# A change to a kernel

A Trainium2 kernel in raw Bass. Each change is traced through the code before it is run; then its result is given, and at the end why.

## The inputs

From the reference program:

~~~python
D_MODEL = 1024
BATCH = 1
SEQ = 1024
DEPTH = 1
CHUNK = 64
D_MIX = D_MODEL
M_HEADS = 4
M_WIDTH = D_MIX // 2
M_HEAD_DIM = M_WIDTH // M_HEADS
CONV_K = 4
A_HEAD_DIM = 64
A_WIDTH = D_MIX - M_WIDTH
A_HEADS = A_WIDTH // A_HEAD_DIM
A_KV_HEADS = 2
A_GROUPS = A_HEADS // A_KV_HEADS
WINDOW = 128
W_CHUNKS = WINDOW // CHUNK
REL_BUCKETS = 32
REL_MAX_DIST = 128
N_GROUPS = 4
EXPERTS_PER_GROUP = 4
N_EXPERTS = N_GROUPS * EXPERTS_PER_GROUP
TOP_K_INNER = 2
D_EXPERT = 512
RMS_EPS = 1e-6
PROJ_SIZES = (M_WIDTH, M_WIDTH, M_WIDTH, M_WIDTH, M_HEADS, M_HEADS,
              A_WIDTH, A_KV_HEADS * A_HEAD_DIM, A_KV_HEADS * A_HEAD_DIM)
PROJ_WIDTH = sum(PROJ_SIZES)
F_GATE_OFFSET = 4 * M_WIDTH + M_HEADS
kernel_name = "hymba_mlstm_swa_sink_hier_moe"
_drawn_inputs = setup_inputs
def setup_inputs(seed: int = 0) -> dict:
    key = jax.random.key(seed)
    ks = jax.random.split(key, 20)
    f32 = jnp.float32
    nrm = lambda k, shape, sc: jax.random.normal(k, shape, f32) * sc
    b_in = nrm(ks[2], (DEPTH, PROJ_WIDTH), 0.02)
    b_in = b_in.at[:, F_GATE_OFFSET:F_GATE_OFFSET + M_HEADS].add(jnp.linspace(3.0, 6.0, M_HEADS))
    return {
        "x": nrm(ks[0], (BATCH, SEQ, D_MODEL), 1.0),
        "norm_mix": 1.0 + nrm(ks[1], (DEPTH, D_MODEL), 0.02),
        "w_in": nrm(ks[3], (DEPTH, D_MODEL, PROJ_WIDTH), D_MODEL ** -0.5),
        "b_in": b_in,
        "conv_qk": nrm(ks[4], (DEPTH, CONV_K, 2 * M_WIDTH), CONV_K ** -0.5),
        "mlstm_norm": 1.0 + nrm(ks[5], (DEPTH, M_WIDTH), 0.02),
        "sinks": nrm(ks[6], (DEPTH, A_HEADS), 0.5),
        "rel_bias": nrm(ks[7], (REL_BUCKETS, A_HEADS), 0.5),
        "w_out": nrm(ks[8], (DEPTH, D_MIX, D_MODEL), D_MIX ** -0.5),
        "norm_ffn": 1.0 + nrm(ks[9], (DEPTH, D_MODEL), 0.02),
        "w_grp": nrm(ks[10], (DEPTH, D_MODEL, N_GROUPS), D_MODEL ** -0.5),
        "b_grp": nrm(ks[11], (DEPTH, N_GROUPS), 0.01),
        "w_er": nrm(ks[12], (DEPTH, D_MODEL, N_EXPERTS), D_MODEL ** -0.5),
        "b_er": nrm(ks[13], (DEPTH, N_EXPERTS), 0.01),
        "w_gate": nrm(ks[14], (DEPTH, N_EXPERTS, D_MODEL, D_EXPERT), D_MODEL ** -0.5),
        "w_up": nrm(ks[15], (DEPTH, N_EXPERTS, D_MODEL, D_EXPERT), D_MODEL ** -0.5),
        "w_down": nrm(ks[16], (DEPTH, N_EXPERTS, D_EXPERT, D_MODEL), D_EXPERT ** -0.5),
        "norm_final": 1.0 + nrm(ks[17], (D_MODEL,), 0.02),
    }
def setup_inputs(seed=0):
    import zlib
    import numpy as np
    out = dict(_drawn_inputs(seed))
    spreads = {}
    factors = {'mlstm_norm': 3.302,
     'sinks': 8.0,
     'b_grp': 15.47,
     'b_er': 20.486,
     'norm_final': 8.258,
     'norm_ffn': 3.346}
    for name, (base, spread) in spreads.items():
        noise = np.random.default_rng([zlib.crc32(name.encode()), seed]).standard_normal(out[name].shape)
        drawn = base * np.exp(spread * noise) if base else spread * noise
        out[name] = __import__('jax').numpy.asarray(drawn.astype(out[name].dtype))
    for name, factor in factors.items():
        out[name] = (out[name] * factor).astype(out[name].dtype)
    return out
~~~

## The kernel

This version passes the check below. Parts that the changes do not touch are left out, as marked.

~~~python
from contextlib import ExitStack
import numpy as np
import concourse.bass as bass
from concourse import mybir
P = 128
S = 1024
D = 1024
NT = S // P
KD = D // P
H = 4
QC = 64
NQ = S // QC
A_PAIRS = 4
NE = 16
F = 512
TG = 8
UNIT = 256
MAXU = 23
NU = 28
SPLITS = 3
EPS = 1e-6
BIG = 3.0e38
A_SCALE = 64 ** -0.5
M_SCALE = 0.25 * 128 ** -0.5
PROJ = 2824
C_MV, C_G, C_AQ, C_AK = 1024, 2048, 2056, 2568
CONST = {}
# ... lines 28 to 32 left out
NCONST = _at
def bucket(rel):
    n = abs(rel)
    large = 8 + sum(n * n >= 64 * 2 ** k for k in range(1, 8))
    return (16 if rel > 0 else 0) + (n if n < 8 else large)
def constants():
    c = np.zeros((P, NCONST), np.float32)
    def put(name, a):
        lo, hi = CONST[name]
        c[:a.shape[0], lo:lo + a.shape[1]] = a
# ... lines 43 to 46 left out
    put("iota", np.tile(r, (P, 1)))
# ... lines 48 to 53 left out
    put("u", np.tile(np.arange(NU), (P, 1)))
    put("u128", np.tile(UNIT * np.arange(NU) + P, (P, 1)))
    put("prio", np.tile([4.0, 3.0, 2.0, 1.0], (P, 1)))
    return c
def build(nc, x, norm_mix, w_in, b_in, conv_qk, mlstm_norm, sinks, rel_bias, w_out, norm_ffn,
          w_grp, b_grp, w_er, b_er, w_gate, w_up, w_down, norm_final, consts, out):
    fp32, f32r, i32 = mybir.dt.float32, mybir.dt.float32r, mybir.dt.int32
    ALU, ACT, AX = mybir.AluOpType, mybir.ActivationFunctionType, mybir.AxisListType
    KB = 1024
    x2d, out2d = x[0], out[0]
    w_in, b_in, w_out = w_in[0], b_in[0], w_out[0]
    bias_rows = nc.dram_tensor("bias_rows", [8, QC, 192], fp32, kind="Internal").ap()
    xn_dram = nc.dram_tensor("xn_dram", [S, D], fp32, kind="Internal").ap()
    vo_dram = nc.dram_tensor("vo_dram", [S, D], fp32, kind="Internal").ap()
    y_dram = nc.dram_tensor("y_dram", [MAXU * UNIT, D], fp32, kind="Internal").ap()
    ctx = ExitStack()
    with ctx:
        slab_bytes = 207 * KB + 512
        SLAB0 = -(-nc.sbuf_base // 64) * 64
        ctx.enter_context(nc.sbuf_tensor("slab", [P, slab_bytes // 4], fp32))
        top = [0]
        def region(nbytes):
            at = top[0]
            top[0] += -(-nbytes // 64) * 64
            assert top[0] <= slab_bytes, top[0]
            return at
        def at(name, offset, shape, dt=fp32):
            return nc.alloc_sbuf_tensor_at(name, shape, dt, offset=SLAB0 + offset)
        def small(name, shape, dt=fp32):
            n = 4
            for s in shape[1:]:
                n *= s
            return at(name, region(n), shape, dt)
# ... lines 87 to 89 left out
        nsink = small("nsink", [P, A_PAIRS])
# ... lines 91 to 109 left out
        VW = P + 1
        GATE = H * VW
        vm_at = region(4 * NT * (GATE + 512))
        VM = at("VM", vm_at, [P, NT, GATE + 512])
        V1 = VM[:, :, 0:GATE].rearrange("p t (h w) -> p t h w", w=VW)
        HNL = at("HNL", vm_at, [P, KD, S], f32r)
        hn_at = region(32 * KB)
        HNH = at("HNH", hn_at, [P, KD, S], f32r)
        hT = at("hT", hn_at, [P, H, S])
        xnb = at("xnb", hn_at + 16 * KB, [P, 2, D])
        xnT = at("xnT", hn_at + 24 * KB, [P, KD, P])
        sqx = at("sqx", hn_at + 28 * KB, [P, D])
        ring_at = region(32 * KB)
        WP = at("WP", ring_at, [P, 2, KD, 2, 256], f32r)
        wout = at("wout", ring_at, [P, KD, D])
        qk_at = region(32 * KB)
        XT = at("XT", qk_at, [P, NT, D])
        qT = at("qT", qk_at, [P, H, S])
        kT = at("kT", qk_at + 16 * KB, [P, H, S])
        rowI, rowF, rowB, rowM, rowA, rowX, rowR = (
            at(n, qk_at + 4 * KB * i, [H, S])
            for i, n in enumerate(("rowI", "rowF", "rowB", "rowM", "rowA", "rowX", "rowR")))
        aq_at = region(16 * KB)
        aqT = at("aqT", aq_at, [P, A_PAIRS, S])
        xs = at("xs", aq_at, [P, 2, D])
        nmb = at("nmb", aq_at + 8 * KB, [P, D])
        junk = at("junk", aq_at + 12 * KB, [P, D])
        akv_at = region(8704 + 8192)
        akb = at("akb", akv_at, [P, 2, QC + S])
        av = at("av", akv_at + 8704, [P, NT, P])
        avs = at("avs", akv_at + 8704 + 4096, [P, NT, P])
# ... lines 141 to 150 left out
        satt_at = region(4 * KB)
        satt = at("satt", satt_at, [P, A_PAIRS, P])
        pts = at("pts", satt_at + 2 * KB, [P, A_PAIRS, P])
        wgs = at("wgs", satt_at, [P, KD, 2, 64], f32r)
        biasT = small("biasT", [P, A_PAIRS, P])
        tb_at = region(4 * KB)
        tb = at("tb", tb_at, [P, D])
# ... lines 158 to 164 left out
        RAW = at("RAW", qk_at, [P, 6, 2048])
        e_at = [hn_at]
        def ebuf(name, shape, dt=fp32):
            n = 4
            for s in shape[1:]:
                n *= s
            o = e_at[0]
            e_at[0] += n
            return at(name, o, shape, dt)
        WH = ebuf("WH", [P, 3, 2048], f32r)
        WL = ebuf("WL", [P, 3, 2048], f32r)
        XG = ebuf("XG", [P, 2, D])
        SG = ebuf("SG", [P, 2, F])
        HB = ebuf("HB", [P, 2, F])
        assert e_at[0] <= qk_at
        e_at[0] = qk_at + 48 * KB
        XH = ebuf("XH", [P, 2, KD, UNIT], f32r)
        XL = ebuf("XL", [P, 2, KD, UNIT], f32r)
        HH = ebuf("HH", [P, 4, UNIT], f32r)
        HL = ebuf("HL", [P, 4, UNIT], f32r)
        YB = ebuf("YB", [P, 2, D])
        assert e_at[0] <= slab_bytes, e_at[0]
        d_at = [qk_at + 48 * KB]
        def dbuf(name, shape, dt=fp32):
            n = 4
            for s in shape[1:]:
                n *= s
            o = d_at[0]
            d_at[0] += n
            return at(name, o, shape, dt)
# ... lines 195 to 212 left out
        YG = at("YG", qk_at, [P, 4, 2, D])
        OUTB = at("OUTB", hn_at, [P, 2, D])
        fjunk = at("fjunk", hn_at + 8 * KB, [P, D])
        nfin = at("nfin", hn_at + 12 * KB, [P, D])
        PS = ctx.enter_context(nc.psum_tensor("PS", [P, 8, 512], fp32))
        def C(name, rows=P):
            lo, hi = CONST[name]
            return cst[0:rows, lo:hi]
        ident = C("ident")
        def semaphore(name):
            return ctx.enter_context(nc.semaphore(name))
        s_cst = semaphore("s_cst")
        s_nmb = semaphore("s_nmb")
        s_rows45 = semaphore("s_rows45")
        s_relt = semaphore("s_relt")
        s_bb = semaphore("s_bb")
        s_sink = semaphore("s_sink")
        s_mln = semaphore("s_mln")
        s_wg8 = semaphore("s_wg8")
        s_wr = semaphore("s_wr")
        s_wout = semaphore("s_wout")
        s_xr0 = semaphore("s_xr0")
        s_xr1 = semaphore("s_xr1")
        s_nfb = semaphore("s_nfb")
        s_nfin = semaphore("s_nfin")
        s_bias = semaphore("s_bias")
        s_biasT = semaphore("s_biasT")
        s_fill = semaphore("s_fill")
        s_xnst0 = semaphore("s_xnst0")
        s_xnst1 = semaphore("s_xnst1")
        s_yst = semaphore("s_yst")
        s_ones = semaphore("s_ones")
        s_pw = semaphore("s_pw")
        s_pre0 = semaphore("s_pre0")
        s_avz = semaphore("s_avz")
        s_cols_ps = semaphore("s_cols_ps")
        s_cols = semaphore("s_cols")
        s_rb_ps = semaphore("s_rb_ps")
        s_rb = semaphore("s_rb")
        s_dve = semaphore("s_dve")
        s_ssq = semaphore("s_ssq")
        s_var = semaphore("s_var")
        s_rstd = semaphore("s_rstd")
        s_xs = semaphore("s_xs")
        s_xhi = semaphore("s_xhi")
        s_wgz = semaphore("s_wgz")
        s_gb = semaphore("s_gb")
        s_wgh = semaphore("s_wgh")
        s_wgl = semaphore("s_wgl")
        s_phi = semaphore("s_phi")
        s_plo = semaphore("s_plo")
        s_job = semaphore("s_job")
        s_eva = semaphore("s_eva")
        s_evd = semaphore("s_evd")
        s_akdup = semaphore("s_akdup")
        s_avdup = semaphore("s_avdup")
        s_lf1 = semaphore("s_lf1")
        s_lf2 = semaphore("s_lf2")
        s_lf3 = semaphore("s_lf3")
        s_row = semaphore("s_row")
        s_colt = semaphore("s_colt")
        s_col = semaphore("s_col")
        s_cole = semaphore("s_cole")
        s_sc = semaphore("s_sc")
        s_att1 = semaphore("s_att1")
        s_exp = semaphore("s_exp")
        s_att2 = semaphore("s_att2")
        s_ptt = semaphore("s_ptt")
        s_pts = semaphore("s_pts")
        s_o = semaphore("s_o")
        s_oe = semaphore("s_oe")
        s_conv = semaphore("s_conv")
        s_tanh = semaphore("s_tanh")
        s_silu = semaphore("s_silu")
        s_mog = semaphore("s_mog")
        s_mb = semaphore("s_mb")
        s_st = semaphore("s_st")
        s_arg = semaphore("s_arg")
        s_e = semaphore("s_e")
        s_i = semaphore("s_i")
        s_kw = semaphore("s_kw")
        s_pt = semaphore("s_pt")
        s_qs = semaphore("s_qs")
        s_num = semaphore("s_num")
        s_sb = semaphore("s_sb")
        s_cu = semaphore("s_cu")
        s_sq = semaphore("s_sq")
        s_ms2 = semaphore("s_ms2")
        s_pow = semaphore("s_pow")
        s_comb = semaphore("s_comb")
        s_hh = semaphore("s_hh")
        s_ht = semaphore("s_ht")
        s_hte = semaphore("s_hte")
        s_wo = semaphore("s_wo")
        s_x2 = semaphore("s_x2")
        s_ss2 = semaphore("s_ss2")
        s_var2 = semaphore("s_var2")
        s_rs2 = semaphore("s_rs2")
        s_xn = semaphore("s_xn")
        s_rt = semaphore("s_rt")
        s_rte = semaphore("s_rte")
        s_rl = semaphore("s_rl")
        s_lg = semaphore("s_lg")
        s_d1 = semaphore("s_d1")
        s_d2 = semaphore("s_d2")
        s_mk = semaphore("s_mk")
        s_rk = semaphore("s_rk")
        s_oh = semaphore("s_oh")
        s_ix = semaphore("s_ix")
        s_tab = semaphore("s_tab")
        s_idx = semaphore("s_idx")
        s_whi = semaphore("s_whi")
        s_wlo = semaphore("s_wlo")
        s_wused = semaphore("s_wused")
        s_idxc = semaphore("s_idxc")
        s_gath = semaphore("s_gath")
        s_xt = semaphore("s_xt")
        s_xh = semaphore("s_xh")
        s_xl = semaphore("s_xl")
        s_th = semaphore("s_th")
        s_sil = semaphore("s_sil")
        s_hb = semaphore("s_hb")
        s_htt = semaphore("s_htt")
        s_hhi = semaphore("s_hhi")
        s_hlo = semaphore("s_hlo")
        s_dn1 = semaphore("s_dn1")
        s_ye = semaphore("s_ye")
        s_f1 = semaphore("s_f1")
        s_f2a = semaphore("s_f2a")
        s_fv = semaphore("s_fv")
        s_f3 = semaphore("s_f3")
        s_f4 = semaphore("s_f4")
        s_out0 = semaphore("s_out0")
        s_out1 = semaphore("s_out1")
        s_xin = [semaphore(f"s_xin{i}") for i in range(NT)]
        s_w = [semaphore(f"s_w{i}") for i in range(2)]
        s_vst = [semaphore(f"s_vst{i}") for i in range(4)]
        s_vm = [semaphore(f"s_vm{i}") for i in range(NT)]
        s_raw = [semaphore(f"s_raw{j}") for j in range(6)]
        s_yg = [semaphore(f"s_yg{j}") for j in range(4)]
        JOBS = [("x", i, h) for i in range(NT) for h in range(2)]
# ... lines 354 to 360 left out
        NJ = len(JOBS)
        def emptied_by_act(n):
            return JOBS[n][0] in ("ak", "aq", "mk", "mq")
        def emptied(n):
            act = emptied_by_act(n)
            return (s_eva if act else s_evd), sum(emptied_by_act(m) == act for m in range(n + 1))
        GROUPS = [C_AK, C_AQ, C_AQ + 256, 512, 768, 0, 256, C_MV, C_MV + 256, C_MV + 512, C_MV + 768]
        NG = len(GROUPS)
        GROUP_OF = {"ak": lambda a: 0, "av": lambda a: 0, "aq": lambda a: 1 + a // 2, "mk": lambda a: 3 + a // 2,
                    "mq": lambda a: 5 + a // 2, "mv": lambda a: 7 + a, "mo": lambda a: 9 + a}
        LAST_JOB = {}
# ... lines 372 to 375 left out
        def bcast(ap_1d, n):
            return bass.AP(ap_1d.tensor, ap_1d.offset, [[0, P], [1, n]])
        def head_ps(bank, h):
            if h < 3:
                return PS[:, bank, VW * h:VW * h + VW]
            return PS[:, 4, 0:VW] if bank == 1 else PS[:, 4, 256:256 + VW]
        num3 = PS[:, 1, 0:3 * VW].rearrange("p (h w) -> p h w", w=VW)
        def store_xn(sp, c):
            sp.wait_ge(s_xn, c + 1)
            sp.dma_start(xn_dram[c * P:(c + 1) * P, :], xnb[:, c % 2, :]).then_inc((s_xnst0, s_xnst1)[c % 2], 16)
        wg8_if = wg8[:, :, :].rearrange("p k (c b) -> p k c b", c=2)
        def gate_cols(part):
            return wgs[:, :, part, :].rearrange("p k (c b) -> p k c b", c=2)[:, :, :, 0:H]
        TURN = {1: (0, 1), 2: (0, 2), 3: (0, 3), 4: (1, 0), 5: (0, 4), 6: (0, 5), 7: (1, 1), 8: (1, 2), 9: (1, 3)}
        def load_group(sp, g):
            for h in range(2):
                if g >= 1:
                    sp.wait_ge(s_plo, 2 * g - 1 + h)
                sp.dma_start(wraw[:, h, :, :],
                             w_in_v[:, 4 * h:4 * h + 4, GROUPS[g]:GROUPS[g] + 256]).then_inc(s_w[h], 16)
        def group_hi(act, g):
            for h in range(2):
                act.wait_ge(s_w[h], 16 * g + 16)
                if g >= 2:
                    act.wait_ge(s_job, LAST_JOB[g - 2] + 1)
                nc.scalar.activation(WP[:, g % 2, 4 * h:4 * h + 4, 0, :], wraw[:, h, :, :], ACT.Copy).then_inc(s_phi, 1)
        def group_lo(dve, g):
            for h in range(2):
                dve.wait_ge(s_phi, 2 * g + h + 1)
                nc.vector.tensor_tensor(WP[:, g % 2, 4 * h:4 * h + 4, 1, :], wraw[:, h, :, :],
                                        WP[:, g % 2, 4 * h:4 * h + 4, 0, :].bitcast(fp32),
                                        ALU.subtract).then_inc(s_plo, 1)
        def split_after(n):
            return [g + 2 for g in range(NG - 2) if LAST_JOB[g] == n]
        def evac_x_hi(act, i):
            for n in (2 * i, 2 * i + 1):
                act.wait_ge(s_job, n + 1)
                k = 4 * (n % 2)
                nc.scalar.activation(HNH[:, k:k + 4, P * i:P * i + P],
                                     PS[:, n % 4, :].rearrange("p (a b) -> p a b", a=4), ACT.Copy).then_inc(s_xhi, 1)
        def store_vo(sp, m):
            if m < 8:
                sp.wait_ge(*emptied(SLOT0 + 16 + m))
            else:
                sp.wait_ge(s_mog, m - 7)
            off, i = 256 * (m // 4), m % 4
            sp.dma_start(vo_dram[2 * P * i:2 * P * i + 2 * P, off:off + 256].rearrange("(t p) n -> p t n", p=P),
                         vo[:, m % 4, :, :]).then_inc(s_vst[m % 4], 16)
        def router_evac(act, c, half):
            act.wait_ge(s_rt, 2 * c + half + 1)
            nc.scalar.activation(xnT[:, 4 * half:4 * half + 4, :], PS[:, 7, :].rearrange("p (a b) -> p a b", a=4),
                                 ACT.Copy).then_inc(s_rte, 1)
        block = ctx.enter_context(nc.Block())
        @block.sync
        def _(sp):
# ... lines 431 to 435 left out
            for g in range(NG):
                load_group(sp, g)
                if g == 0:
# ... lines 439 to 445 left out
                    with nc.allow_non_contiguous_dma(reason="8 biases"):
                        for r in range(2):
                            sp.dma_start(gbias[32 * r:32 * r + H, :], bass.AP(
                                b_in.tensor, b_in.offset + C_G + H * r, [[1, H], [1, 1]])).then_inc(s_gb, 16)
                if g == 1:
                    sp.wait_ge(s_rb, 1)
                    sp.dma_start(bias_rows, rbrow[:, :].unsqueeze(1).to_broadcast([8, QC, 192])).then_inc(s_bias, 16)
                    sp.wait_ge(s_bias, 16)
                    for h in range(2 * A_PAIRS):
                        src = bass.AP(bias_rows.tensor, h * QC * 192 + QC - 1, [[191, QC], [1, P]])
                        sp.dma_start(biasT[QC * (h % 2):QC * (h % 2) + QC, h // 2, :], src).then_inc(s_biasT, 16)
                if g == 2:
                    for t in range(2):
                        w = emptied(JOBS.index(("ak", 0, t)))
                        sp.wait_ge(*w)
                    sp.dma_start(akb[QC:P, 0, QC:], akb[0:QC, 0, QC:]).then_inc(s_akdup, 16)
                    sp.dma_start(akb[0:QC, 1, QC:], akb[QC:P, 1, QC:]).then_inc(s_akdup, 16)
                    sp.wait_ge(*emptied(JOBS.index(("av", 0, 3))))
                    sp.dma_start(avs[QC:P, :, :], av[0:QC, :, :]).then_inc(s_avdup, 16)
                    sp.dma_start(avs[0:QC, 1:, :], av[QC:P, 0:NT - 1, :]).then_inc(s_avdup, 16)
                if g >= 3:
                    if g == 3:
                        sp.wait_ge(s_ones, 1)
                    for u in range(g - 3, MAXU, NG - 3):
                        first = u * UNIT + (P if u < NE else 0)
                        rows = (u + 1) * UNIT - first
                        sp.dma_start(y_dram[first:first + rows, :].rearrange("(p r) (a n) -> p (r a) n", p=P, n=P),
# ... lines 473 to 502 left out
            def load_piece(j, e):
                w, k0 = pieces[j]
                nk, width = (4, F) if j < 4 else (2, D)
                src = w[0, bass.ds(e, 1), :, :].rearrange("e (k p) n -> p (e k) n", p=P)[:, k0:k0 + nk, :]
                sp.dma_start(RAW[:, j, :].rearrange("p (k n) -> p k n", n=width), src).then_inc(s_raw[j], 16)
            sp.wait_ge(s_num, NT)
            sp.wait_ge(s_kw, NT - 1)
# ... lines 510 to 523 left out
            with sp.Fori(0, MAXU) as u:
                with sp.If(u < n_units):
# ... lines 526 to 531 left out
                    sp.wait_ge(s_ye, 2 * u + 4)
                    second = sp.value_load(tab[0:1, bass.ds(u + NU, 1)], min_val=0, max_val=1)
                    with sp.If(second > 0):
                        sp.dma_start(y_dram[bass.ds(u * UNIT, UNIT), :].rearrange("(h p) n -> p h n", p=P),
                                     YB[:, :, :]).then_inc(s_yst, 16)
                    with sp.If(second < 1):
                        sp.dma_start(y_dram[bass.ds(u * UNIT, P), :], YB[:, 0, :]).then_inc(s_yst, 16)
            sp.wait_ge(s_yst, 16 * n_units + 16)
            for i in range(NT):
# ... lines 541 to 545 left out
        def _(pool):
# ... lines 547 to 553 left out
                nc.gpsimd.tensor_tensor(stat[:, 16 + i:17 + i], stat[:, 8 + i:9 + i], stat[:, 32:33],
                                        ALU.pow).then_inc(s_rstd, 1)
            with nc.allow_non_contiguous_dma(reason="8 sinks"):
                for h2 in range(2):
                    src = bass.AP(sinks.tensor, sinks.offset + h2, [[0, QC], [2, A_PAIRS]])
                    pool.dma_start(nsink[QC * h2:QC * h2 + QC, :], src).then_inc(s_sink, 16)
            pool.dma_start(mlnh[:, :], bcast(mlstm_norm, F)).then_inc(s_mln, 16)
            with nc.allow_non_contiguous_dma(reason="router weights of 4 and 16 columns"):
                pool.dma_start(wr[:, :, 0:4], w_grp[0].rearrange("(k p) n -> p k n", p=P)).then_inc(s_wr, 16)
# ... lines 563 to 580 left out
            def settle(col):
                nc.gpsimd.tensor_tensor(stat[:, col:col + 1], stat[:, 32:33], stat[:, 32:33], ALU.add)
            def gather_half(hf):
                nc.gpsimd.indirect_dma_start(
                    XG[:, hf, :], None, xn_dram, bass.IndirectOffsetOnAxis(ap=idxc[:, hf:hf + 1], axis=0)
                ).then_inc(s_gath, 16)
            def gather(u, n):
                nc.gpsimd.tensor_copy(idxc[:, :], idx[:, bass.ds(2 * u, 2)]).then_inc(s_idxc, 1)
                pool.wait_ge(s_idxc, n + 1)
                settle(41)
                gather_half(0)
# ... lines 592 to 609 left out
            for j in range(6):
                pool.wait_ge(s_raw[j], 16 * n_units + (32 if j == 0 else 16))
            pool.wait_ge(s_gath, 32 * n_units + 64)
            settle(42)
            pool.dma_start(nfin[:, :], bcast(norm_final, D)).then_inc(s_nfin, 16)
            def fetch(i):
                for r in range(2):
                    nc.gpsimd.indirect_dma_start(
                        YG[:, i % 4, r, :], None, y_dram, bass.IndirectOffsetOnAxis(ap=sli[:, i, r:r + 1], axis=0)
                    ).then_inc(s_yg[i % 4], 16)
# ... lines 620 to 633 left out
        def _(act):
            A = nc.scalar.activation
# ... lines 636 to 656 left out
            for t in range(2):
                n = JOBS.index(("ak", 0, t))
                act.wait_ge(s_job, n + 1)
                bank = PS[:, n % 4, :]
                A(akb[0:QC, 0, QC + 512 * t:QC + 512 * t + 512], bank[0:QC, :], ACT.Identity, bias=cols[0:QC, 44:45])
                A(akb[QC:P, 1, QC + 512 * t:QC + 512 * t + 512], bank[QC:P, :], ACT.Identity,
                  bias=cols[QC:P, 44:45]).then_inc(s_eva, 1)
            group_hi(act, 2)
            for p in range(A_PAIRS):
                for t in range(2):
                    n = JOBS.index(("aq", p, t))
                    act.wait_ge(s_job, n + 1)
                    A(aqT[:, p, 512 * t:512 * t + 512], PS[:, n % 4, :], ACT.Identity,
                      bias=cols[:, 40 + p:41 + p]).then_inc(s_eva, 1)
                    for g in split_after(n):
                        group_hi(act, g)
# ... lines 673 to 676 left out
            for j in range(33):
                n = SLOT0 + j
                if j < 32 and emptied_by_act(n):
                    kind, h, t = JOBS[n]
                    f = h if kind == "mq" else 4 + h
                    order = j // 2
                    if t == 0 and order >= 2:
# ... lines 684 to 686 left out
                    act.wait_ge(s_job, n + 1)
                    A(pre[:, order % 2, 3 + 512 * t:515 + 512 * t], PS[:, n % 4, :], ACT.Identity,
                      bias=cols[:, 32 + f:33 + f]).then_inc(s_eva, 1)
                for g in split_after(n):
                    group_hi(act, g)
                if j % 2 == 0:
                    c = j // 2
                    if c >= 1:
                        act.wait_ge(s_o, c)
                        A(aqT[:, :, QC * (c - 1):QC * c], PS[:, 7, 0:256].rearrange("p (a b) -> p a b", a=4),
                          ACT.Copy).then_inc(s_oe, 1)
                    if 1 <= c <= 8:
                        act.wait_ge(s_conv, c)
                        dst_ = (kT if c <= 4 else qT)[:, (c - 1) % 4, :]
                        A(tb[:, :], dst_, ACT.Tanh, scale=0.5).then_inc(s_tanh, 1)
                    if c < NQ:
                        act.wait_ge(s_att1, c + 1)
                        for p in range(A_PAIRS):
                            last = A(satt[:, p, :], satt[:, p, :], ACT.Exp, bias=smx[:, 1, p:p + 1],
                                     accum_out=smx[:, 2, p:p + 1])
                        A(smx[:, 4, :], smx[:, 3, :], ACT.Exp).then_inc(s_exp, 1)
                else:
                    c = j // 2
                    if c >= 1:
                        act.wait_ge(s_o, c)
                    act.wait_ge(s_ptt, c + 1)
                    A(pts[:, :, :], PS[:, 6, :].rearrange("p (a b) -> p a b", a=4), ACT.Copy).then_inc(s_pts, 1)
                if j >= 25:
                    m = j - 25
# ... lines 716 to 721 left out
            def weights(s):
                act.wait_ge(s_arg, s + 1)
                A(arg[:, :, :], arg[:, :, :], ACT.Exp).then_inc(s_e, 1)
                for h in range(H):
                    last = A(ibc[:, h, :], PS[:, 0, P * h:P * h + P], ACT.Exp, bias=rbc[:, h, s:s + 1])
                last.then_inc(s_i, 1)
# ... lines 728 to 749 left out
            def hi_piece(u, d):
                later, j = TURN[d] if d else (0, 0)
                act.wait_ge(s_raw[j], 16 * (u + later) + 16)
                act.wait_ge(s_wused, 6 * u + d + 1)
                A(WH[:, d % SPLITS, :], RAW[:, j, :], ACT.Copy).then_inc(s_whi, 1)
            def x_hi(u, g, par):
                act.wait_ge(s_xt, 4 * u + g + 1)
                A(XH[:, par, 2 * g:2 * g + 2, :], PS[:, 6 + g % 2, :].rearrange("p (a b) -> p a b", a=2),
                  ACT.Copy).then_inc(s_xh, 1)
            def hidden_hi(u, n, hf):
                act.wait_ge(s_htt, 2 * u + n + 1)
                A(HH[:, :, P * hf:P * hf + P], PS[:, 7 - hf, :].rearrange("p (a b) -> p a b", a=4),
                  ACT.Copy).then_inc(s_hhi, 1)
# ... lines 763 to 807 left out
        def _(dve):
            V = nc.vector
            linked = [0]
            def link(ins):
                linked[0] += 1
                ins.then_inc(s_dve, 1)
                dve.wait_ge(s_dve, linked[0])
            def four(bank):
                return PS[:, bank, :].rearrange("p (a b) -> p a b", a=4)
            V.memset(ones[:, :], 1.0).then_inc(s_ones, 1)
            V.memset(pre[:, :, 0:3], 0.0).then_inc(s_pre0, 1)
            V.memset(akb[:, :, 0:QC], 0.0)
            V.memset(avs[0:QC, 0, :], 0.0).then_inc(s_avz, 1)
            V.memset(r24[:, 0:1], 0.0)
            V.memset(wgs[:, :, :, :].bitcast(fp32), 0.0).then_inc(s_wgz, 1)
            dve.wait_ge(s_nmb, 16)
            def evac_x(i):
                for n in (2 * i, 2 * i + 1):
                    dve.wait_ge(s_xhi, n + 1)
                    k = 4 * (n % 2)
                    V.tensor_tensor(HNL[:, k:k + 4, P * i:P * i + P], four(n % 4),
                                    HNH[:, k:k + 4, P * i:P * i + P].bitcast(fp32), ALU.subtract).then_inc(s_evd, 1)
# ... lines 830 to 847 left out
            for t in range(2):
                n = JOBS.index(("gates", 0, t))
                half = slice(512 * t, 512 * t + 512)
                dve.wait_ge(s_job, n + 1)
                V.tensor_scalar(rowI[:, half], PS[0:H, n % 4, :], gbias[0:H, :], None, ALU.add)
                V.tensor_scalar(rowF[:, half], PS[32:32 + H, n % 4, :], gbias[32:32 + H, :], None,
                                ALU.add).then_inc(s_evd, 1)
            dve.wait_ge(*emptied(n))
            V.scalar_tensor_tensor(rowX[:, :], rowF[:, :], -1.0, rowF[:, :], ALU.mult, ALU.max).then_inc(s_lf1, 1)
            dve.wait_ge(s_sink, 32)
            V.tensor_scalar(nsink[:, :], nsink[:, :], -1.0, None, ALU.mult)
            dve.wait_ge(s_mln, 16)
            V.tensor_scalar(mlnh[:, :], mlnh[:, :], 0.5, None, ALU.mult)
# ... lines 861 to 888 left out
            group_lo(dve, 4)
            dve.wait_ge(s_biasT, 16 * 2 * A_PAIRS)
            for j in range(33):
                n = SLOT0 + j
                if 16 <= j < 32:
                    kind, g, i = JOBS[n]
                    off = 0 if kind == "mv" else 512
                    if j == 16:
                        dve.wait_ge(s_conv, 8)
# ... lines 898 to 907 left out
                if j % 2 == 0:
                    if c < NQ:
                        dve.wait_ge(s_sc, c + 1)
                        if c >= 1:
                            dve.wait_ge(s_ptt, c)
                        link(V.scalar_tensor_tensor(satt[:, :, :], four(4 + c % 2), A_SCALE, biasT[:, :, :],
                                                    ALU.mult, ALU.add))
                        if c == 0:
                            link(V.memset(satt[:, :, 0:QC], -1e30))
                        link(V.tensor_reduce(smx[:, 0, :], satt[:, :, :], AX.X, ALU.max))
                        link(V.scalar_tensor_tensor(smx[:, 1, :], smx[:, 0, :], -1.0, nsink[:, :], ALU.mult, ALU.min))
                        V.tensor_tensor(smx[:, 3, :], smx[:, 1, :], nsink[:, :], ALU.subtract).then_inc(s_att1, 1)
                    if 1 <= c <= 8:
                        dve.wait_ge(s_tanh, c)
                        d_ = (kT if c <= 4 else qT)[:, (c - 1) % 4, :]
                        V.scalar_tensor_tensor(d_, tb[:, :], 1.0, d_, ALU.add, ALU.mult).then_inc(s_silu, 1)
                    if c < NQ:
                        dve.wait_ge(s_exp, c + 1)
                        link(V.tensor_tensor(smx[:, 5, :], smx[:, 2, :], smx[:, 4, :], ALU.add))
                        link(V.reciprocal(smx[:, 6, :], smx[:, 5, :]))
                        V.tensor_tensor(satt[:, :, :], satt[:, :, :],
                                        smx[:, 6, :].unsqueeze(2).to_broadcast([P, A_PAIRS, P]),
                                        ALU.mult).then_inc(s_att2, 1)
                elif c < 8:
                    dve.wait_ge(*emptied(n))
                    d_ = (kT if c < 4 else qT)[:, c % 4, :]
                    ch = (4 + c) % 8
                    link(V.tensor_scalar(d_, pre[:, c % 2, 0:S], cols[:, ch:ch + 1], None, ALU.mult))
# ... lines 936 to 941 left out
                if j >= 25:
# ... lines 943 to 945 left out
                    V.scalar_tensor_tensor(vo[:, i, :, :],
                                           tb[:, 0:512].rearrange("p (a b) -> p a b", a=2), 1.0,
                                           mlnh[:, 256 * g:256 * g + 256].unsqueeze(1).to_broadcast([P, 2, 256]),
                                           ALU.add, ALU.mult).then_inc(s_mog, 1)
            dve.wait_ge(s_o, NQ)
            V.memset(Cst[:, :, :], 0.0)
            dve.wait_ge(s_job, NJ)
            V.memset(V1[:, :, :, P:VW], 1.0)
            dve.wait_ge(s_cole, 3)
            def x2_half(c, half):
                dve.wait_ge(s_wo, 2 * c + half + 1)
                dve.wait_ge((s_xr0, s_xr1)[c % 2], 16 * (c // 2) + 16)
                V.tensor_tensor(VM[:, c, 512 * half:512 * half + 512], PS[:, 5 + half, :],
                                xr[:, c % 2, 512 * half:512 * half + 512], ALU.add).then_inc(s_x2, 1)
            def exponents(s):
                dve.wait_ge(s_mb, s + 1)
                for h in range(H):
                    last = V.scalar_tensor_tensor(arg[:, h, :], PS[:, 0, P * h:P * h + P], colA[:, s, h:h + 1],
                                                  C("negm"), ALU.add, ALU.min)
                last.then_inc(s_arg, 1)
# ... lines 966 to 1034 left out
            def top(values, m, tmp, onehot):
                link(V.tensor_reduce(m, values, AX.X, ALU.max))
                link(V.tensor_tensor(tmp, values, m.unsqueeze(2).to_broadcast([P, NT, 4]), ALU.is_equal))
                link(V.tensor_tensor(tmp, tmp, prio, ALU.mult))
                link(V.tensor_reduce(dm[:, 7, :], tmp, AX.X, ALU.max))
                link(V.tensor_tensor(onehot, tmp, dm[:, 7, :].unsqueeze(2).to_broadcast([P, NT, 4]), ALU.is_equal))
# ... lines 1041 to 1094 left out
            def over_units(v):
                return v.unsqueeze(1).to_broadcast([P, NU, NE])
            def over_experts(v):
                return v.unsqueeze(2).to_broadcast([P, NU, NE])
# ... lines 1099 to 1109 left out
            def lo_piece(u, d):
                dve.wait_ge(s_whi, 6 * u + d + 1)
                V.tensor_tensor(WL[:, d % SPLITS, :], RAW[:, TURN[d][1] if d else 0, :],
                                WH[:, d % SPLITS, :].bitcast(fp32), ALU.subtract).then_inc(s_wlo, 1)
            def x_lo(u, g, par):
                dve.wait_ge(s_xh, 4 * u + g + 1)
                V.tensor_tensor(XL[:, par, 2 * g:2 * g + 2, :], PS[:, 6 + g % 2, :].rearrange("p (a b) -> p a b", a=2),
                                XH[:, par, 2 * g:2 * g + 2, :].bitcast(fp32), ALU.subtract).then_inc(s_xl, 1)
            def hidden_lo(u, n, hf):
                dve.wait_ge(s_hhi, 2 * u + n + 1)
                V.tensor_tensor(HL[:, :, P * hf:P * hf + P], PS[:, 7 - hf, :].rearrange("p (a b) -> p a b", a=4),
                                HH[:, :, P * hf:P * hf + P].bitcast(fp32), ALU.subtract).then_inc(s_hlo, 1)
# ... lines 1122 to 1168 left out
        def _(pe):
            mm, tr = nc.tensor.matmul, nc.tensor.transpose
            pe.wait_ge(s_cst, 16)
            def split3(bank, ah, al, bh, bl, start, stop):
                mm(bank, ah, bh, start=start, stop=False)
                mm(bank, ah, bl, start=False, stop=False)
                return mm(bank, al, bh, start=False, stop=stop)
            def both(bank, i, w):
                for k in range(KD):
                    mm(bank, HNH[:, k, P * i:P * i + P], w[:, k, :, :], start=(k == 0), stop=False)
                    last = mm(bank, HNL[:, k, P * i:P * i + P], w[:, k, :, :], start=False, stop=(k == KD - 1))
                return last
# ... lines 1181 to 1221 left out
            pe.wait_ge(s_relt, 16)
            mm(PS[0:8, 5, 0:192], relt[:, :], C("onehot", 32), start=True, stop=True).then_inc(s_rb_ps, 1)
            for n in range(2 * NT, JOBS.index(("aq", 0, 0))):
                job(n)
# ... lines 1226 to 1245 left out
            for j in range(33):
# ... lines 1247 to 1249 left out
                if j % 2 == 0:
                    if c >= 1:
                        pe.wait_ge(s_pts, c)
                        if c >= 2:
                            pe.wait_ge(s_oe, c - 1)
                        v_ = (avs if (c - 1) % 2 == 0 else av)[:, (c - 1) // 2, :]
                        for kv in range(2):
                            for h2 in range(2):
                                last = mm(PS[QC * h2:QC * h2 + QC, 7, P * kv:P * kv + P].rearrange(
                                              "p (a b) -> p a b", a=2),
                                          v_[:, QC * kv:QC * kv + QC],
                                          pts[:, 2 * kv:2 * kv + 2, QC * h2:QC * h2 + QC], start=True, stop=True)
                        last.then_inc(s_o, 1)
                    if c < NQ:
                        if c >= 2:
                            pe.wait_ge(s_att1, c - 1)
                        for p in range(A_PAIRS):
                            for h2 in range(2):
                                part = slice(QC * h2, QC * h2 + QC)
                                last = mm(PS[part, 4 + c % 2, P * p:P * p + P], aqT[part, p, QC * c:QC * c + QC],
                                          akb[part, p // 2, QC * c:QC * c + P], start=True, stop=True)
                        last.then_inc(s_sc, 1)
                else:
                    pe.wait_ge(s_att2, c + 1)
                    if c >= 1:
                        pe.wait_ge(s_pts, c)
                    for p in range(A_PAIRS):
                        last = tr(PS[:, 6, P * p:P * p + P], satt[:, p, :], ident)
                    last.then_inc(s_ptt, 1)
            pe.wait_ge(*emptied(NJ - 1))
            pe.wait_ge(s_silu, 8)
            pe.wait_ge(s_oe, NQ)
            def project(c, half):
                if c >= 1:
                    pe.wait_ge(s_x2, 2 * (c - 1) + half + 1)
                if c == 0:
                    pe.wait_ge(s_wout, 64)
                if half == 0:
                    pe.wait_ge(s_hte, c + 1)
                for k in range(KD):
                    h_ = (hT if k < 4 else aqT)[:, k % 4, P * c:P * c + P]
                    last = mm(PS[:, 5 + half, :], h_, wout[:, k, 512 * half:512 * half + 512],
                              start=(k == 0), stop=(k == KD - 1))
                last.then_inc(s_wo, 1)
            def router_transposes(c, half):
                if half == 0:
                    pe.wait_ge(s_xn, c + 1)
                    if c >= 1:
                        pe.wait_ge(s_lg, c)
                else:
                    pe.wait_ge(s_rte, 2 * c + 1)
                for k in range(4):
                    kk = 4 * half + k
                    last = tr(PS[:, 7, P * k:P * k + P], xnb[:, c % 2, P * kk:P * kk + P], ident)
                last.then_inc(s_rt, 1)
            def minus_m(s):
                for h in range(H):
                    last = mm(PS[:, 0, P * h:P * h + P], C("sel", H)[:, P * h:P * h + P], nMR[:, P * s:P * s + P],
                              start=True, stop=True)
                last.then_inc(s_mb, 1)
            minus_m(0)
            for s in range(NT + 3):
                if s < NT:
                    tok = slice(P * s, P * s + P)
                    if s >= 1:
                        pe.wait_ge(s_cu, s)
# ... lines 1316 to 1365 left out
            mm(PS[:, 0, 0:P], C("tri"), m_, start=True, stop=True)
            mm(PS[:, 0, P:2 * P], ones[:, :], m_, start=True, stop=True).then_inc(s_rk, 1)
            for m in range(2 * NT):
                pe.wait_ge(s_oh, m + 1)
# ... lines 1370 to 1373 left out
            def x_group(g):
                for k in range(2):
                    for hf in range(2):
                        last = tr(PS[:, 6 + g % 2, UNIT * k + P * hf:UNIT * k + P * hf + P],
                                  XG[:, hf, P * (2 * g + k):P * (2 * g + k) + P], ident)
                last.then_inc(s_xt, 1)
            def gate_up(par, j, slot, hf, chunks=range(4)):
                for k in chunks:
                    kk = 4 * (j // 2) + k
                    last = split3(PS[:, 2 * hf + j % 2, :], XH[:, par, kk, P * hf:P * hf + P],
                                  XL[:, par, kk, P * hf:P * hf + P], WH[:, slot, F * k:F * k + F],
                                  WL[:, slot, F * k:F * k + F], kk == 0, kk == KD - 1)
                return last
            def down(j, slot, hf, half):
                bank = PS[:, 1 + 2 * half if hf else 4 + half, :]
                for k in range(2):
                    f = 2 * (j - 4) + k
                    w = slice(D * k + 512 * half, D * k + 512 * half + 512)
                    last = split3(bank, HH[:, f, P * hf:P * hf + P], HL[:, f, P * hf:P * hf + P],
                                  WH[:, slot, w], WL[:, slot, w], f == 0, f == 3)
                return last
            def hidden_transposes(u, n, hf):
                pe.wait_ge(s_hb, 2 * u + n + 1)
                pe.wait_ge(s_xl, 4 * u + n + 7)
                for f in range(4):
                    last = tr(PS[:, 7 - hf, P * f:P * f + P], HB[:, hf, P * f:P * f + P], ident)
                last.then_inc(s_htt, 1)
            def has_second(u):
                return pe.value_load(tab[0:1, bass.ds(u + NU, 1)], min_val=0, max_val=1)
# ... lines 1403 to 1460 left out
_INS = ['x', 'norm_mix', 'w_in', 'b_in', 'conv_qk', 'mlstm_norm', 'sinks', 'rel_bias', 'w_out', 'norm_ffn',
        'w_grp', 'b_grp', 'w_er', 'b_er', 'w_gate', 'w_up', 'w_down', 'norm_final']
def kernel(**inputs):
# ... lines 1464 to 1467 left out
    for name in _INS + ["consts"]:
        a = constants() if name == "consts" else np.ascontiguousarray(inputs[name])
        arrays[f"in_{name}_dram"] = a
        args.append(nc.dram_tensor(f"in_{name}_dram", a.shape, mybir.dt.from_np(a.dtype), kind="ExternalInput").ap())
    args.append(nc.dram_tensor("out_0_dram", (1, S, D), mybir.dt.float32, kind="ExternalOutput").ap())
# ... lines 1473 to 1476 left out
~~~

## The check

Each version is built for the chip and then run in the instruction-level simulator with its race detector on. The run must end, and the outputs must be finite and agree with the reference within bounds. A version can fail by a data race, a semaphore race, a deadlock, NaN or inf, wrong values, a read of memory that it has not written, or a refusal by the build. The simulator fills memory that was never written with NaN and refuses most reads of bytes that still belong to an earlier tile.

## Change 1, to the kernel above

~~~diff
--- before.py
+++ after.py
@@ -453,7 +453,8 @@
                     sp.wait_ge(s_bias, 16)
                     for h in range(2 * A_PAIRS):
                         src = bass.AP(bias_rows.tensor, h * QC * 192 + QC - 1, [[191, QC], [1, P]])
-                        sp.dma_start(biasT[QC * (h % 2):QC * (h % 2) + QC, h // 2, :], src).then_inc(s_biasT, 16)
+                        j = h // 2 % 2
+                        sp.dma_start(biasT[QC * j:QC * j + QC, 2 * (h // 4) + h % 2, :], src).then_inc(s_biasT, 16)
                 if g == 2:
                     for t in range(2):
                         w = emptied(JOBS.index(("ak", 0, t)))
@@ -554,9 +555,10 @@
                 nc.gpsimd.tensor_tensor(stat[:, 16 + i:17 + i], stat[:, 8 + i:9 + i], stat[:, 32:33],
                                         ALU.pow).then_inc(s_rstd, 1)
             with nc.allow_non_contiguous_dma(reason="8 sinks"):
-                for h2 in range(2):
-                    src = bass.AP(sinks.tensor, sinks.offset + h2, [[0, QC], [2, A_PAIRS]])
-                    pool.dma_start(nsink[QC * h2:QC * h2 + QC, :], src).then_inc(s_sink, 16)
+                for j in range(2):
+                    src = bass.AP(sinks.tensor, sinks.offset + 2 * j, [[0, QC], [4, 2], [1, 2]])
+                    pool.dma_start(nsink[QC * j:QC * j + QC, :].rearrange("p (a b) -> p a b", a=2),
+                                   src).then_inc(s_sink, 16)
             pool.dma_start(mlnh[:, :], bcast(mlstm_norm, F)).then_inc(s_mln, 16)
             with nc.allow_non_contiguous_dma(reason="router weights of 4 and 16 columns"):
                 pool.dma_start(wr[:, :, 0:4], w_grp[0].rearrange("(k p) n -> p k n", p=P)).then_inc(s_wr, 16)
@@ -1255,19 +1257,17 @@
                         v_ = (avs if (c - 1) % 2 == 0 else av)[:, (c - 1) // 2, :]
                         for kv in range(2):
                             for h2 in range(2):
-                                last = mm(PS[QC * h2:QC * h2 + QC, 7, P * kv:P * kv + P].rearrange(
-                                              "p (a b) -> p a b", a=2),
-                                          v_[:, QC * kv:QC * kv + QC],
-                                          pts[:, 2 * kv:2 * kv + 2, QC * h2:QC * h2 + QC], start=True, stop=True)
+                                last = mm(PS[QC * h2:QC * h2 + QC, 7, P * kv:P * kv + P],
+                                          v_[:, QC * kv:QC * kv + QC], pts[:, 2 * kv + h2, :], start=True, stop=True)
                         last.then_inc(s_o, 1)
                     if c < NQ:
                         if c >= 2:
                             pe.wait_ge(s_att1, c - 1)
-                        for p in range(A_PAIRS):
-                            for h2 in range(2):
-                                part = slice(QC * h2, QC * h2 + QC)
-                                last = mm(PS[part, 4 + c % 2, P * p:P * p + P], aqT[part, p, QC * c:QC * c + QC],
-                                          akb[part, p // 2, QC * c:QC * c + P], start=True, stop=True)
+                        for b in range(A_PAIRS):
+                            kv, h2 = b // 2, b % 2
+                            part = slice(QC * h2, QC * h2 + QC)
+                            last = mm(PS[:, 4 + c % 2, P * b:P * b + P], aqT[part, 2 * kv:2 * kv + 2, QC * c:QC * c + QC],
+                                      akb[part, kv, QC * c:QC * c + P], start=True, stop=True)
                         last.then_inc(s_sc, 1)
                 else:
                     pe.wait_ge(s_att2, c + 1)
~~~

### Trace

1. The diff, hunk by hunk.
- Sync queue, g == 1: the `biasT` destination for head h moves from partitions QC*(h%2), block h//2 to partitions QC*j with j = h//2%2, block 2*(h//4)+h%2. The source and `s_biasT` are unchanged.
- Pool queue: the `nsink` loads become two DMAs with source [[0,64],[4,2],[1,2]] at offset 2*j. Each still adds 16 to `s_sink`.
- PE, even slots: the value product into PS bank 7 reads `pts[:, 2 * kv + h2, :]` in place of a strided pair. `s_o` is kept.
- PE, scores: eight matmuls into bank 4 + c%2 become four, each with all 128 output partitions. The stationary operand is `aqT[part, 2 * kv:2 * kv + 2, ...]`. `s_sc` is kept.

2. Head layout of the scores. `aqT[64*h2.., p, :]` holds head 2p+h2. For block b, kv = b//2 and h2 = b%2, and the stationary columns run over pair 2kv+j and then q. Output partition 64j+q of block b is therefore head 4kv+2j+h2.
- b = 0: heads 0 (j=0) and 2 (j=1).
- b = 1: heads 1 and 3.
- b = 2: heads 4 and 6.
- b = 3: heads 5 and 7.

All eight heads occur once, and each block has one kv, which equals head//4 as before.

3. Does `biasT` agree? h=0 gives j 0, block 0. h=1 gives j 0, block 1. h=2 gives j 1, block 0. h=3 gives j 1, block 1. h=6 gives j = 3%2 = 1, block 2. h=7 gives j 1, block 3. This is the table of step 2. The eight destinations are distinct and cover 2 halves × 4 blocks, so nothing is left unwritten. Vector waits `s_biasT` at 16*2*4 = 128, and eight DMAs supply 128.

4. Does `nsink` agree? The source index is 2j + 4a + b2, with a = kv and b2 = h2. Destination column 2a+b2 is block 2kv+h2. For j=1 the columns receive sinks 2, 3, 6, 7, which are heads 2, 3, 6, 7 in blocks 0, 1, 2, 3. Shapes are [64,2,2] on both sides, and dim 0 of the destination steps one partition. `dve.wait_ge(s_sink, 32)` matches two increments of 16. The source stays inside 8 elements, since the maximum is 2+4+1 = 7.

5. The softmax operates per partition and block: `smx[:, 0, :]`, `nsink`, the `Exp` bias `smx[:, 1, p:p + 1]`. It does not depend on which head sits where. The c = 0 mask `satt[:, :, 0:QC]` covers columns for every head. Reading `four(4 + c % 2)` finds all 128×512 elements written by the four new matmuls (columns 128b to 128b+127), so no unwritten PSUM is read.

6. Value product. The transpose of `satt[:, b, :]` puts keys on partitions and 64j+q on columns, in `pts[:, b, :]`. The new moving operand for (kv, h2) is 128 columns, j then q. The output goes to partitions 64*h2, columns 128kv+64j+q. Scalar copies PS bank 7 as four blocks of 64 to `aqT[:, pair, ...]`, with pair = 2kv+j. Head 2*(2kv+j)+h2 lands at half h2, as before. The row span is the full 128 keys for all four products, and the h2 halves of the output are different quadrants. The output slice is [64,128] against a stationary operand of 64 columns and a moving operand of 128, so the sizes agree.

7. Waits. Nothing was removed. For c = 0 there is no wait on `s_att1`. For c = 2, bank 4 is rewritten after `pe.wait_ge(s_att1, 1)`, so Vector has read chunk 0. For c = 15 the wait is 14 and the bank is 5, read for chunk 13. The Scalar write of `aqT` columns of chunk c-1 needs `s_o` >= c, issued after the scores of c-1, so the wider stationary read of chunk c touches other columns. `akb[part, kv, ...]` in both halves is read as before, since old p//2 with both halves read the same set.

8. Operand form of the scores matmul. The contraction is 64 rows, starting at partition 0 or 64 for both operands. The stationary operand has 2×64 = 128 columns, with a step of 1024 elements between pairs. The moving operand is 128 wide, and the output is 128 columns in one 2 KiB bank. Partition starts of 0 and 64 are legal row positions. Each matmul is its own start/stop group on disjoint columns, so clearing the written-bits of the bank destroys no open sum.

9. Which part of the array writes which part of the bank? Old code: h2 = 0 used rows 0-63 and wrote partitions 0-63, while h2 = 1 used rows 64-127 and wrote partitions 64-127. Adjacent matmuls from different row tiles met in one bank but in different quadrants.
New code at c = 0: b = 0 uses rows 0-63 and writes PS partitions 0-127 of bank 4, columns 0-127. b = 1 uses rows 64-127 and writes partitions 0-127 of bank 4, columns 128-255. b = 2 returns to rows 0-63 and b = 3 to rows 64-127. All four touch all four quadrants of the same bank.

10. Does queue order separate b = 0 from b = 1? The Trainium skill's TensorE page ("Packing small matmuls") states that matmuls on different row groups run concurrently, about 4 ns apart, although they start and end in program order. Its PSUM page states that two TensorE writes from different row tiles of one tiling mode into one bank × quadrant raise `PSUM_COLLISION`, and that software must synchronise them. Disjoint columns do not help, because a bank is one RAM per partition. Between b = 0 and b = 1 there is no `wait_ge`; only the last of the four carries `s_sc`. The suspicion stands at chunk 0 and repeats for all 16 chunks, in bank 4 or 5.

11. Do other printed matmuls already do this? `minus_m` uses H rows from partition 0, the `relt` product starts at partition 0, and `project`, `split3` and `both` use full height. No printed pair alternates row tiles within one bank and quadrant. Parts of PE are left out and give no support either way.

12. Weighing. The arithmetic and the permutation of heads are consistent throughout, and the semaphores balance, so wrong values, hang and unwritten reads are unlikely. The one fault is in the scores loop: row tiles 0-63 and 64-127 write the same quadrants of one bank back to back with nothing ordering them. The forecast is a PSUM bank conflict at the first chunk's scores. The remaining doubt is whether the race detector treats two writes of one engine to disjoint columns as a conflict; if it does not, the version would pass.

Verdict before the run: it fails with a data race (chance of passing: 36 in 100).

### Result

The version was refused by the build.

~~~text
AssertionError: matmul: the stationary operand (lhsT) lowers to [[4096, 64], [1024, 2], [1, 64]], which must be a [K, M] pattern with exactly one free dimension (got 3 dims including the partition dim); slice or rearrange lhsT so its free dims merge (the compiler back end: "RHS AP can only have one free dimension")
  line 1473, in kernel: build(nc, *args)
  line 1170, in build: @block.tensor
  line 1269, in _: last = mm(PS[:, 4 + c % 2, P * b:P * b + P], aqT[part, 2 * kv:2 * kv + 2, QC * c:QC * c + QC],
~~~

## Why change 1 failed

Another version passed the same check. Against the failing version (the hunks that bear on the fault; 4 others are left out):

~~~diff
--- before.py
+++ after.py
@@ -130,7 +130,10 @@
             at(n, qk_at + 4 * KB * i, [H, S])
             for i, n in enumerate(("rowI", "rowF", "rowB", "rowM", "rowA", "rowX", "rowR")))
         aq_at = region(16 * KB)
-        aqT = at("aqT", aq_at, [P, A_PAIRS, S])
+        aqT = at("aqT", aq_at, [P, 2, NT, 2 * P])
+        aqQ = aqT[:, :, :, :].rearrange("p k t (c j q) -> p k (t c) j q", c=2, j=2)
+        aqC = aqT[:, :, :, :].rearrange("p k t (c w) -> p k (t c) w", c=2)
+        aqO = aqT[:, :, :, :].rearrange("p k t (j c q) -> p k t j c q", j=2, c=2)
         xs = at("xs", aq_at, [P, 2, D])
         nmb = at("nmb", aq_at + 8 * KB, [P, D])
         junk = at("junk", aq_at + 12 * KB, [P, D])
@@ -668,7 +671,8 @@
                 for t in range(2):
                     n = JOBS.index(("aq", p, t))
                     act.wait_ge(s_job, n + 1)
-                    A(aqT[:, p, 512 * t:512 * t + 512], PS[:, n % 4, :], ACT.Identity,
+                    A(aqQ[:, p // 2, 8 * t:8 * t + 8, p % 2, :], PS[:, n % 4, :].rearrange("p (c q) -> p c q", q=QC),
+                      ACT.Identity,
                       bias=cols[:, 40 + p:41 + p]).then_inc(s_eva, 1)
                     for g in split_after(n):
                         group_hi(act, g)
@@ -695,7 +699,10 @@
                     c = j // 2
                     if c >= 1:
                         act.wait_ge(s_o, c)
-                        A(aqT[:, :, QC * (c - 1):QC * c], PS[:, 7, 0:256].rearrange("p (a b) -> p a b", a=4),
+                        if c < NQ:
+                            act.wait_ge(s_sc, c + 1)
+                        A(aqO[:, :, (c - 1) // 2, :, (c - 1) % 2, :],
+                          PS[:, 7, 0:256].rearrange("p (k j q) -> p k j q", k=2, j=2),
                           ACT.Copy).then_inc(s_oe, 1)
                     if 1 <= c <= 8:
                         act.wait_ge(s_conv, c)
@@ -1258,15 +1267,15 @@
                         for kv in range(2):
                             for h2 in range(2):
                                 last = mm(PS[QC * h2:QC * h2 + QC, 7, P * kv:P * kv + P],
-                                          v_[:, QC * kv:QC * kv + QC], pts[:, 2 * kv + h2, :], start=True, stop=True)
+                                          v_[:, QC * kv:QC * kv + QC], pts[:, 2 * h2 + kv, :], start=True, stop=True)
                         last.then_inc(s_o, 1)
                     if c < NQ:
-                        if c >= 2:
-                            pe.wait_ge(s_att1, c - 1)
+                        if c >= 1:
+                            pe.wait_ge(s_att1, c)
                         for b in range(A_PAIRS):
-                            kv, h2 = b // 2, b % 2
+                            h2, kv = b // 2, b % 2
                             part = slice(QC * h2, QC * h2 + QC)
-                            last = mm(PS[:, 4 + c % 2, P * b:P * b + P], aqT[part, 2 * kv:2 * kv + 2, QC * c:QC * c + QC],
+                            last = mm(PS[:, 4 + h2, P * kv:P * kv + P], aqC[part, kv, c, :],
                                       akb[part, kv, QC * c:QC * c + P], start=True, stop=True)
                         last.then_inc(s_sc, 1)
                 else:
@@ -1287,7 +1296,7 @@
                 if half == 0:
                     pe.wait_ge(s_hte, c + 1)
                 for k in range(KD):
-                    h_ = (hT if k < 4 else aqT)[:, k % 4, P * c:P * c + P]
+                    h_ = hT[:, k, P * c:P * c + P] if k < 4 else aqT[:, (k - 4) // 2, c, P * (k % 2):P * (k % 2) + P]
                     last = mm(PS[:, 5 + half, :], h_, wout[:, k, 512 * half:512 * half + 512],
                               start=(k == 0), stop=(k == KD - 1))
                 last.then_inc(s_wo, 1)
~~~

The build stops at the first scores matmul. Its stationary operand is `aqT[part, 2 * kv:2 * kv + 2, QC * c:QC * c + QC]`, cut from `[P, A_PAIRS, S]`. The pairs lie S = 1024 elements apart and each contributes a run of 64, so the slice lowers to `[[4096, 64], [1024, 2], [1, 64]]`. The two free dims would merge only if the outer step were 64.

The rule comes from the message: the stationary operand must be a `[K, M]` pattern with exactly one free dimension. The old scores matmul kept to it with a single pair `p`. The old two-dim slice of `pts` was the moving operand, not the stationary one.

The repair changes storage. `aqT` becomes `[P, 2, NT, 2 * P]`, and the evacuation through `aqQ` puts both pairs' 64 queries of a chunk next to each other. `aqC[part, kv, c, :]` is then one contiguous run of 128, which cures the fault. Attention output goes back through `aqO` in `(j c q)` order, so `project` still gets 128 contiguous token columns. For an even output chunk, its j = 1 half lands on queries of the next chunk. The added `act.wait_ge(s_sc, c + 1)` holds that write until the next chunk's scores have read them.

On a chip. The build refuses this version, so no program exists and nothing reaches a chip.

The trace in hindsight. Step 8 went wrong. It wrote "The stationary operand has 2×64 = 128 columns, with a step of 1024 elements between pairs" and passed the operand on column count, partition starts and bank size. It never asked whether a stationary pattern may have two free dims. The printed `aqT = at("aqT", aq_at, [P, A_PAIRS, S])` fixes the step at 1024 against a run of 64, so the dims cannot merge. The other printed stationary slices whose layout is visible, such as `HNH[:, k, P * i:P * i + P]`, have one free dim.

Steps 9 and 10 named a second fault: row tiles 0-63 and 64-127 writing the same quadrants of bank `4 + c % 2` with no wait between. It rests on the Trainium skill's PSUM page, but it was not run, because the build stopped first. The passing version does not have it: `PS[:, 4 + h2, P * kv:P * kv + P]` gives each row tile its own bank. Step 12 ranked that conflict first and did not consider a refusal by the build.

To carry over. When a matmul is widened by slicing its stationary operand across a second dim, write out the [step, count] pairs and check that the free dims merge into one. Do this before looking at banks and waits, and do not infer it from a multi-dim moving operand.
